# A change to a kernel

A Trainium2 kernel in Tile. Each change is traced through the code before it is run; then its result is given, and at the end why.

## The inputs

From the reference program:

~~~python
D_MODEL = 1024
BATCH = 1
SEQ = 1024
DEPTH = 1
ML_WIDTH = D_MODEL
ML_HEADS = 4
ML_HEAD_DIM = ML_WIDTH // ML_HEADS
ML_CHUNK = 128
CONV_WIDTH = 5
DA_WIDTH = D_MODEL
DA_HEADS = 8
DA_V_DIM = DA_WIDTH // DA_HEADS
DA_QK_DIM = DA_V_DIM // 2
Q_BLOCK = 128
ROPE_THETA = 10000.0
NORM_EPS = 1e-6
SEG_SIZES = (ML_WIDTH,) * 5 + (4 * ML_HEADS,) + (DA_WIDTH,) * 4 + (D_MODEL,) * 2
PROJ_WIDTH = sum(SEG_SIZES)
kernel_name = "hybrid_mlstm_diffattn_gated_block"
_drawn_inputs = setup_inputs
def setup_inputs(seed: int = 0) -> dict:
    key = jax.random.key(seed)
    ks = jax.random.split(key, 14)
    f32 = jnp.float32
    x = jax.random.normal(ks[0], (BATCH, SEQ, D_MODEL), f32)
    positions = (jnp.arange(SEQ, dtype=jnp.int32)[None, :]
                 + jax.random.randint(ks[1], (BATCH, 1), 0, 1024, dtype=jnp.int32))
    norm_g = 1.0 + 0.02 * jax.random.normal(ks[2], (DEPTH, D_MODEL), f32)
    w_in = jax.random.normal(ks[3], (DEPTH, D_MODEL, PROJ_WIDTH), f32) * D_MODEL ** -0.5
    zeros_h = jnp.zeros((ML_HEADS,), f32)
    f_off = jnp.linspace(3.0, 6.0, ML_HEADS, dtype=f32)
    gate_offsets = jnp.stack([zeros_h, f_off, zeros_h, f_off])
    ml_gate_b = 0.1 * jax.random.normal(ks[4], (DEPTH, 4, ML_HEADS), f32) + gate_offsets[None]
    ml_conv_w = jax.random.normal(ks[5], (DEPTH, CONV_WIDTH, 2 * ML_WIDTH), f32) * CONV_WIDTH ** -0.5
    ml_norm_g = 1.0 + 0.02 * jax.random.normal(ks[6], (DEPTH, ML_HEADS, ML_HEAD_DIM), f32)
    da_lambda = 0.1 * jax.random.normal(ks[7], (DEPTH, 4, DA_QK_DIM), f32)
    da_subln_g = 1.0 + 0.02 * jax.random.normal(ks[8], (DEPTH, DA_V_DIM), f32)
    gate_b = 0.02 * jax.random.normal(ks[9], (DEPTH, 2, D_MODEL), f32)
    w_branch_a = jax.random.normal(ks[10], (DEPTH, ML_WIDTH, D_MODEL), f32) * ML_WIDTH ** -0.5
    w_branch_b = jax.random.normal(ks[11], (DEPTH, DA_WIDTH, D_MODEL), f32) * DA_WIDTH ** -0.5
    w_out = jax.random.normal(ks[12], (DEPTH, D_MODEL, D_MODEL), f32) * D_MODEL ** -0.5
    final_g = 1.0 + 0.02 * jax.random.normal(ks[13], (D_MODEL,), f32)
    return {"x": x, "positions": positions, "norm_g": norm_g, "w_in": w_in,
            "ml_gate_b": ml_gate_b, "ml_conv_w": ml_conv_w, "ml_norm_g": ml_norm_g,
            "da_lambda": da_lambda, "da_subln_g": da_subln_g, "gate_b": gate_b,
            "w_branch_a": w_branch_a, "w_branch_b": w_branch_b, "w_out": w_out,
            "final_g": final_g}
def setup_inputs(seed=0):
    import zlib
    import numpy as np
    out = dict(_drawn_inputs(seed))
    spreads = {}
    factors = {'norm_g': 4.497, 'ml_norm_g': 8.0, 'da_subln_g': 8.0, 'gate_b': 8.0, 'final_g': 2.741}
    for name, (base, spread) in spreads.items():
        noise = np.random.default_rng([zlib.crc32(name.encode()), seed]).standard_normal(out[name].shape)
        drawn = base * np.exp(spread * noise) if base else spread * noise
        out[name] = __import__('jax').numpy.asarray(drawn.astype(out[name].dtype))
    for name, factor in factors.items():
        out[name] = (out[name] * factor).astype(out[name].dtype)
    return out
~~~

## The kernel

This version passes the check below. Parts that the changes do not touch are left out, as marked.

~~~python
import numpy as np
import concourse.bass as bass
import concourse.tile as tile
from concourse import mybir
from concourse.masks import make_identity
F32 = mybir.dt.float32
F32R = mybir.dt.float32r
I32 = mybir.dt.int32
AF = mybir.ActivationFunctionType
ALU = mybir.AluOpType
AX = mybir.AxisListType
S = 1024
D = 1024
EPS = 1e-6
NH_A, DH = 4, 256
NH_B = 8
L = 256
NC = S // L
NB = L // 128
# ... lines 20 to 29 left out
FILL = (1, 0, 0, 0, 0, 0, 0, 2)
MM = 0.214
TP = 0.109
LAG = dict(Th=2.2, Sh=3.2, PVh=3.7, Mh=8.1, Fh=5.0, qk=14.0, T=6.8, PV=3.7, M=4.5, F=0.4, TTh=1.9, TT=3.2, POh=1.6,
           PO=1.7, Wh=0.3, W=2.0, STh=2.1, ST=4.9, th=1.8, t=4.1, aq=9.0, outh=6.6, out=14.0, G=18.9)
class Unit:
    __slots__ = ("cost", "fn", "keys", "tag", "hold", "name", "after", "lane")
    def __init__(self, cost, fn, keys=(), tag=None, hold=0.0, name=None, after=(), lane=0):
        self.cost, self.fn, self.keys = cost, fn, keys
        self.tag, self.hold, self.name, self.after, self.lane = tag, hold, name, after, lane
# ... lines 40 to 61 left out
    def add(self, *units):
        for u in units:
            self.put(u)
    def weave(self, *lists):
        lanes = {}
        for i, un in enumerate(lists):
            total, c = sum(u.cost for u in un) or 1.0, 0.0
            for u in un:
                lanes.setdefault((i, u.lane), []).append((c / total, u))
                c += u.cost
        self.coming = {u.name for un in lists for u in un if u.name}
        heads = list(lanes.values())
        while heads:
            best = min(heads, key=lambda l: (max(self.ready(l[0][1]), self.now), l[0][0]))
            u = best.pop(0)[1]
            self.put(u)
            self.coming.discard(u.name)
            heads = [l for l in heads if l]
class Block:
# ... lines 81 to 86 left out
        self.ml, self.opening = False, True
        for n in ("w1", "w2", "wy", "wr"):
            setattr(self, n, _Late(self, "_" + n))
        self.gc = {}
# ... lines 91 to 94 left out
    def tr(self, out, in_):
        k = in_.shape[0]
        self.t.transpose(out, in_, self.ident[0:k, 0:k])
    def rsqrt(self, pool, ssq, scale, bias, name, bufs=1):
        shp = list(ssq.shape)
        t = lambda n: pool.tile(shp, F32, name=f"{name}_{n}", tag=f"rsq{n}{shp[1]}", bufs=bufs)
        val, y, w = t("v"), t("y"), t("w")
        if isinstance(bias, float):
            self.v.tensor_scalar(out=val, in0=ssq, scalar1=scale, scalar2=bias, op0=ALU.mult, op1=ALU.add)
        else:
            self.v.scalar_tensor_tensor(out=val, in0=ssq, scalar=scale, in1=bias, op0=ALU.mult, op1=ALU.add)
        self.p.tensor_tensor(out=y, in0=val, in1=self.mhalf[:, 0:shp[1]], op=ALU.pow)
        self.v.tensor_tensor(out=w, in0=y, in1=y, op=ALU.mult)
        self.v.tensor_tensor(out=w, in0=w, in1=val, op=ALU.mult)
        self.v.tensor_scalar(out=w, in0=w, scalar1=-0.5, scalar2=1.5, op0=ALU.mult, op1=ALU.add)
        self.v.tensor_tensor(out=y, in0=y, in1=w, op=ALU.mult)
        return y
# ... lines 112 to 123 left out
        elif key[0] in ("av", "bv"):
# ... lines 125 to 171 left out
        for seg, i in self.pairs[p]:
# ... lines 173 to 178 left out
        _, p, f = key
# ... lines 180 to 186 left out
        H, Lo = t[:, 0:4], t[:, 4:8]
        lo, hi = slice(0, 4), slice(4, 8)
# ... lines 189 to 213 left out
    def pair_units(self, p, sink):
        v, a = self.v, self.a
        B = lambda half, o: (self.hH[half][:, o:o + 4], self.hL[half][:, o:o + 4])
        T = lambda i: (self.TH[i], self.TL[i])
# ... lines 218 to 253 left out
    def oz_sink(self, i0):
        v, a, box = self.v, self.a, {}
        def sink(i, j, ps, rest):
# ... lines 257 to 263 left out
            else:
                th = self.s0.tile([128, 512], F32, name="tz", tag="tz", bufs=2)
# ... lines 266 to 274 left out
    def conv_sink(self, seg, n):
        v, a, p, box = self.v, self.a, self.p, {}
        def sink(i, j, ps, rest):
# ... lines 278 to 286 left out
            base = (0 if seg == "aq" else 8) + 2 * n + i
            w = lambda j: self.conv[:, j * 16 + base:j * 16 + base + 1]
            y = self.big("y")[:, 0:S]
            for half in range(2):
                o = half * 512
                acc = self.bank("T")
                th = self.s0.tile([128, 512], F32, name="tz", tag="tz", bufs=2)
# ... lines 294 to 300 left out
    def run(self, units):
        order = []
# ... lines 303 to 306 left out
        last = {}
# ... lines 308 to 310 left out
        nxt = 0
        for i, u in enumerate(units):
            if u.keys:
                need = max(order.index(k) for k in u.keys) + 1
                room = lambda k: sum(1 if x[0] == "sw" else 2 for x in self.wt) + (1 if k[0] == "sw" else 2) <= 6
                while nxt < len(order) and (order[nxt][0] != "sw" or hasattr(self, "_s0")) and (nxt < need or nxt <= need + (4 if order[nxt][0] == "sw" else 1) and room(order[nxt])):
                    self.load_w(order[nxt])
                    nxt += 1
            u.fn()
            for k in u.keys:
                if last[k] == i:
                    del self.wt[k]
    PIECES = 8
    def proj(self, key, half, done, H=None, name=None):
        box = {}
        step = 24 // self.PIECES
        def piece(i):
            if i == 0:
                box["ps"] = self.psA.tile([128, 512], F32, name="pj", tag="pj", bufs=2)
            ps, (wH, wL) = box["ps"], self.wt[key]
            rows = H or (lambda k: (self.hH[half][:, k, :], self.hL[half][:, k, :]))
            for n in range(i * step, (i + 1) * step):
                k, m = n // 3, n % 3
                rH, rL = rows(k)
                l, r = ((wH, rH), (wH, rL), (wL, rH))[m]
                self.t.matmul(ps, lhsT=l[:, k, :], rhs=r, start=(n == 0), stop=(n == 23))
            if i == self.PIECES - 1:
                done(ps)
# ... lines 339 to 345 stand in the diff
                box["ps"] = self.psA.tile([128, 2, 256], F32, name="pj", tag="pj", bufs=2)
            ps = box["ps"]
            i, kh, k0 = g // 4, (g // 2) % 2, 2 * (g % 2)
            wH, wL = (wide(x) for x in self.wt[(seg, n, kh)])
            s = 2 * s2 + i
            c = slice((s % 4) * 128, (s % 4) * 128 + 128)
            for k in range(k0, k0 + 2):
                hH, hL = (x[s // 4][:, 4 * kh + k, c] for x in (self.hH, self.hL))
                for m, (l, r) in enumerate(((hH, wH), (hL, wH), (hH, wL))):
                    self.t.matmul(ps[:, i, :], lhsT=l, rhs=r[:, k, :], start=(kh == 0 and k == 0 and m == 0),
                                  stop=(kh == 1 and k == 3 and m == 2))
# ... lines 357 to 363 stand in the diff
        A, q, cp = self.A, self.a, self.const
        self.posi = pool.tile([8, 128], I32, name="posi")
        q.dma_start(out=self.posi, in_=A["positions"].rearrange("o (t c) -> (o t) c", c=128))
        self.inv = pool.tile([128, 32], F32, name="inv")
        q.dma_start(out=self.inv, in_=A["inv_freq"].broadcast_to([128, 32]))
        self.gin = pool.tile([8, 128], F32, name="gin")
        q.dma_start(out=self.gin, in_=A["norm_g"].rearrange("o (t c) -> (o t) c", c=128))
    def load_rest(self, pool):
# ... lines 372 to 378 left out
        q.dma_start(out=self.lp, in_=A["da_lambda"].rearrange("o g c -> o (g c)").broadcast_to([128, 256])
# ... lines 380 to 382 left out
    def norm_gain(self):
        ps = self.bank("T")
        self.tr(ps[:, 0:8], self.gin)
        self.g_in = self.const.tile([128, 8], F32, name="g_in")
        self.v.tensor_copy(self.g_in, ps[:, 0:8])
    def params(self):
        v, cp = self.v, self.const
        ps = self.bank("T")
# ... lines 391 to 395 left out
        self.mlg = cp.tile([128, 8], F32, name="mlg")
# ... lines 397 to 406 left out
    def norm_x(self, pool, i):
        x = self.xs[i]
        ssq = pool.tile([128, 1], F32, name="ssqx", bufs=2)
        sq = pool.tile([128, D], F32, name="sq", tag="sq", bufs=2)
        self.a.activation(out=sq, in_=x, func=AF.Square, accum_out=ssq)
        rs = self.rsqrt(pool, ssq, 1.0 / D, EPS, f"rs{i}", bufs=2)
# ... lines 413 to 426 left out
        f, ps, g = self.f[k], self.xps[k + 4 * half], self.g_in[:, k + 4 * half:k + 4 * half + 1]
# ... lines 428 to 440 left out
        ps = self.bank("T")
# ... lines 442 to 467 left out
        ps = self.bank("T")
# ... lines 469 to 491 left out
    def waves(self, pool):
# ... lines 493 to 495 left out
        sn, cs = t3("sn"), t3("cs")
# ... lines 497 to 512 left out
        ps = self.bank("T")
# ... lines 514 to 516 left out
    def ml_gates(self):
        A, v, a, p, q = self.A, self.v, self.a, self.p, self.q
        cp, pool = self.const, self.w1
        X = {}
        def load():
            X["hm"] = hm = pool.tile([128, 8, DH], F32, name="gch", tag="hl", bufs=1)
            X["sm"] = sm = pool.tile([128, 2, S], F32, name="gsm", tag="kst", bufs=2)[:, 0]
            X["slots"] = [hm[0:64, i, 0:L] for i in range(8)]
            X["used"] = 0
# ... lines 526 to 530 left out
                X["ps"] = self.psA.tile([128, 512], F32, name="pj", tag="pj", bufs=2)
# ... lines 532 to 545 left out
        def rows():
# ... lines 547 to 578 left out
            gg = self.dram.tile([2, 4 * NC, L], F32, name="gg")
# ... lines 580 to 603 left out
        def weights():
            ig, x, nx, e, u, ln, iu, one = X["slots"]
# ... lines 606 to 644 left out
    def gate_units(self, seg, i):
        key = ("w_in", OFF[seg] + 128 * i)
        idx = (0 if seg == "ga" else 8) + i
        def done(half, ps):
            t = self.wpool.tile([128, 512], F32, name="gt", tag="gt")
            self.a.activation(out=t, in_=ps, func=AF.Tanh, scale=0.5, bias=self.gbh[:, idx:idx + 1])
            self.q.dma_start(out=self.tg[seg][i][:, half * 512:(half + 1) * 512], in_=t)
        return sum((self.proj(key, half, lambda ps, half=half: done(half, ps)) for half in range(2)), [])
    def da_proj(self, h, st):
# ... lines 654 to 663 left out
        def second(half, pb):
# ... lines 665 to 667 left out
            qH = w1.tile([128, 2, 512], F32R, name="qH", tag="qH", bufs=3)
            qL = w1.tile([128, 2, 512], F32R, name="qL", tag="qL", bufs=3)
# ... lines 670 to 683 left out
            for o in range(2):
                for x, y in ((qH, 0), (qL, 2)):
                    q.dma_start(out=fb(x[64 * o:64 * o + 64]), in_=dr[0:2, y:y + 2].rearrange("j c i s -> (c i) j s"))
        kz = ("w_in", OFF["bz"] + 128 * h)
        def zz(half, ps):
            st["g", half] = g = w1.tile([128, 512], F32, name="zg", tag="zg", bufs=2)
            a.activation(out=g, in_=ps, func=AF.Tanh, scale=0.5)
            v.scalar_tensor_tensor(out=g, in0=g, scalar=1.0, in1=ps, op0=ALU.add, op1=ALU.mult)
        qk = []
        for half in range(2):
# ... lines 694 to 696 left out
        for half in range(2):
            z[(half + 1) * self.PIECES - 1].after = ((("G", h - 1, half), LAG["G"]),)
        return qk, z
    def da_v(self, n, sts):
        a, v, w1 = self.a, self.v, self.w1
        def done(s2, ps):
            for i, st in enumerate(sts):
                if s2 == 0:
                    st["v"] = tuple(w1.tile([128, 8, 128], F32R, name=f"v{x}", tag=f"v{x}", bufs=3) for x in "HL")
                vH, vL = (x[:, 2 * s2:2 * s2 + 2, :] for x in st["v"])
                src = ps[:, :, 128 * i:128 * i + 128]
# ... lines 708 to 719 stand in the diff
            if t == 0 and j == 0:
                st["Z"] = w1.tile([128, 2, 8], F32, name="Z", tag="Z", bufs=2)
                st["ms"] = w1.tile([128, 8], F32, name="ms", tag="ms", bufs=2)
                st["att"] = w1.tile([128, S], F32, name="att", tag="att", bufs=1)
            qH, qL = st["q", t // 4]
            c = slice((t % 4) * 128, (t % 4) * 128 + 128)
            Z = st["Z"]
            ps = self.bank("S", (128, S))
            for x, first in ((qH, True), (qL, False)):
                for kh in range(2):
                    o = slice(kh * 512, (kh + 1) * 512)
# ... lines 731 to 733 left out
            e = w1.tile([128, S], F32, name=f"e{j}", tag=f"e{j}", bufs=2 if j == 0 else 1)
            a.activation(out=e, in_=ps, func=AF.Exp, bias=nm[:, 0:1], accum_out=Z[:, j, t:t + 1])
# ... lines 736 to 743 left out
        def transposes(t, g):
            pt = st["p", t]
            s = slice((t % 2) * 128, (t % 2) * 128 + 128)
            if t % 2 == 0:
                st["pT", t // 2, g] = (w1.tile([128, 4, 256], F32R, name="pH", tag="pH", bufs=2),
                                       w1.tile([128, 4, 256], F32R, name="pL", tag="pL", bufs=2))
            pH, pL = st["pT", t // 2, g]
            ps = self.bank("T", (128, 4, 128))
            for i in range(4):
                self.tr(ps[:, i, :], pt[:, (4 * g + i) * 128:(4 * g + i + 1) * 128])
            a.copy(pH[:, :, s], ps)
            v.tensor_tensor(out=pL[:, :, s], in0=ps, in1=pH[:, :, s].bitcast(F32), op=ALU.subtract)
        def pv(t2, g):
            vH, vL = st["v"]
            if g == 0:
                st["pv"] = self.bank("PV")
            ps = st["pv"]
            pH, pL = st.pop(("pT", t2, g))
            for i in range(4):
                k = 4 * g + i
                for m, (l, r) in enumerate(((vH, pH), (vH, pL), (vL, pH))):
                    self.t.matmul(ps[:, 0:256], lhsT=l[:, k, :], rhs=r[:, i, :], start=(k == 0 and m == 0), stop=(k == 7 and m == 2))
            if g == 1:
                a.copy(st["att"][:, t2 * 256:(t2 + 1) * 256], ps[:, 0:256])
        def squares(t2):
            pt = self.bank("PV")
# ... lines 770 to 776 left out
            if t2 == 3:
# ... lines 778 to 780 left out
                rs = self.rsqrt(w1, st["ms"], 1.0 / 128.0, zz, "rb")
# ... lines 782 to 786 left out
        def finish():
            rs = st["rs"]
# ... lines 789 to 800 left out
        def scale(half):
            g = st["g", half]
            v.scalar_tensor_tensor(out=g, in0=g, scalar=self.subln, in1=st["rb"], op0=ALU.mult, op1=ALU.mult)
            q.dma_start(out=self.yb[h][:, half * 512:(half + 1) * 512], in_=g)
            if half == 0:
                st["rb"] = w1.tile([128, 512], F32, name="rb", tag="rb", bufs=1)
                spread(1)
        return dict(
            S=lambda t, j: Unit(4 * MM, lambda: scores(t, j), tag="S", hold=LAG["Sh"], name=("S", h, t, j), after=((("qk", h), LAG["qk"]),)),
            T=lambda t, g: Unit(4 * TP, lambda: transposes(t, g), tag="T", hold=LAG["Th"], name=("T", h, t, g),
                                after=((("S", h, t, 1), LAG["T"]),)),
            PV=lambda t2, g: Unit(12 * TP, lambda: pv(t2, g), tag="PV" if g == 0 else None, hold=LAG["PVh"], name=("PV", h, t2, g),
                                  after=((("T", h, 2 * t2 + 1, g), LAG["PV"]),)),
            M=lambda t2: Unit(2 * TP, lambda: squares(t2), tag="PV", hold=LAG["Mh"], name=("M", h, t2),
                              after=((("PV", h, t2, 1), LAG["M"]), (("z", h if t2 == 3 else -1), 0.0))),
            G=lambda half: Unit(0.0, lambda: scale(half), name=("G", h, half)),
            F=lambda: Unit(TP, finish, tag="PV", hold=LAG["Fh"], after=((("M", h, 3), LAG["F"]),)))
    @staticmethod
    def da_cycle(cur, prev, t):
        before = cur if t > 0 else prev
        un = []
        if cur:
            un.append(cur["S"](t, 0))
        own = cur if t >= 4 else prev
        if own and t % 2 == 0:
            un.append(own["M"]((t // 2 - 2) % 4))
        if prev and t in (4, 5):
            un.append(prev["G"](t - 4))
        own = cur if t >= 3 else prev
# ... lines 830 to 832 left out
        if before:
            un.append(before["T"]((t - 1) % 8, 0))
        if cur:
            un.append(cur["S"](t, 1))
        if prev and t == 3:
            un.append(prev["F"]())
# ... lines 839 to 894 stand in the diff
            both = 0 < c < NC - 1
            if both and d == 0:
                pt = loc["kn"][:, c - 1]
            else:
# ... lines 899 to 909 stand in the diff
                a.mul(kH[:, b, :], pt[:, b], w)
                v.scalar_tensor_tensor(out=kL[:, b, :], in0=pt[:, b], scalar=w, in1=kH[:, b, :].bitcast(F32),
# ... lines 912 to 918 stand in the diff
            if i == 0:
                loc["C", d, to] = prev if d == 0 and prev is not None else \
                    w2.tile([128, 2, DH + 2], F32, name=f"C{d}", tag=f"C{d}", bufs=1 if d == 0 else 3)
            C = loc["C", d, to]
            ps = self.bank("T")
# ... lines 924 to 931 stand in the diff
            else:
                v.scalar_tensor_tensor(out=C[:, i, :], in0=prev[:, i, :], scalar=self.dec[:, d, row(c):row(c) + 1],
                                       in1=ps[:, 0:DH + 2], op0=ALU.mult, op1=ALU.add)
        def split(c):
            for d in range(2):
                if (d, c) in ((0, 0), (1, NC - 1)):
                    continue
                C = loc["C", d, c]
# ... lines 940 to 971 stand in the diff
            loc["S", tt] = (Ws, den)
        def t_tile(tt):
# ... lines 974 to 982 stand in the diff
                CH, CL = loc["CS", d]
                pairs = []
                for i in range(2):
# ... lines 986 to 994 stand in the diff
            qn = t2("qn")
            v.tensor_tensor(out=qn[:, ds], in0=inter[:, ds, DH], in1=si[:, ds], op=ALU.mult)
            v.tensor_tensor(out=den[:, ds], in0=den[:, ds], in1=qn[:, ds], op=ALU.add)
            v.scalar_tensor_tensor(out=den, in0=den, scalar=-1.0, in1=den, op0=ALU.mult, op1=ALU.max)
            v.tensor_tensor(out=den, in0=den, in1=gc["emt"][:, row(c), b, :], op=ALU.max)
            r = t2("rr")
# ... lines 1001 to 1020 stand in the diff
            for i in range(NB):
                self.tr(pt[:, i, :], Wc[:, i * 128:(i + 1) * 128])
# ... lines 1023 to 1096 stand in the diff
        h, l = slot("H"), slot("L")
        self.a.copy(h, raw)
        self.v.tensor_tensor(out=l, in0=raw, in1=h.bitcast(F32), op=ALU.subtract)
        return h, l
    def slot(self, which, dt=F32R):
        pool, bufs = {"yb": (self.wy, 16), "mb": (self.wy, 8), "r": (self.wr, 16)}[which]
        return pool.tile([128, S], dt, name="sl_" + which, tag=which, bufs=bufs)
    def mix_units(self, seg, st):
        v, a, p, q = self.v, self.a, self.p, self.q
        def start(i):
            t = self.wy.tile([128, S], F32, name="tgl", tag="tgl", bufs=2)
            q.dma_start(out=t, in_=self.tg[seg][i])
            st["tg"] = t
            if seg == "gb":
# ... lines 1111 to 1114 left out
        def done(i, half, ps):
            c = slice(half * 512, (half + 1) * 512)
            t, m = st["tg"][:, c], st["m", i][:, c]
            if seg == "gb":
                v.scalar_tensor_tensor(out=m, in0=t, scalar=1.0, in1=ps, op0=ALU.add, op1=ALU.mult)
                return
            v.scalar_tensor_tensor(out=t, in0=t, scalar=1.0, in1=ps, op0=ALU.add, op1=ALU.mult)
            v.tensor_tensor(out=m, in0=m, in1=t, op=ALU.add)
            H, Lo = st["mix", i]
            a.mul(H[:, c], m, 0.5)
            v.scalar_tensor_tensor(out=Lo[:, c], in0=m, scalar=0.5, in1=H[:, c].bitcast(F32), op0=ALU.mult, op1=ALU.subtract)
        w = "w_branch_b" if seg == "gb" else "w_branch_a"
        un = []
# ... lines 1128 to 1134 left out
    def load_wo(self, k, st, which):
        row = self.A["w_out"][0][k * 128:(k + 1) * 128, :]
# ... lines 1137 to 1148 left out
    def out_units(self, st):
# ... lines 1150 to 1153 left out
        def load(t):
            x = self.wy.tile([128, D], F32, name="xr", tag="tgl", bufs=2)
            q.dma_start(out=x, in_=A["x"][0][t * 128:(t + 1) * 128, :])
            st["x", t] = x
            st["ssq", t] = self.wy.tile([128, 3], F32, name="ssqo", tag="ssqo", bufs=2)
        cuts = lambda t: (0, 512, 1024) if t < 7 else (0, 512, 768, 1024)
        def piece(t, i, g):
# ... lines 1161 to 1166 left out
                st["ps"] = self.psA.tile([128, 512], F32, name="pj", tag="pj", bufs=2)
# ... lines 1168 to 1174 left out
            x, ssq = st["x", t], st["ssq", t]
            v.tensor_tensor(out=x[:, c], in0=ps, in1=x[:, c], op=ALU.add)
            sq = self.wy.tile([128, D], F32, name="sqo", tag="yraw", bufs=2)
# ... lines 1178 to 1186 left out
            if i == n - 1:
                rs = self.rsqrt(self.wy, ssq[:, i:i + 1], 1.0 / D, st["part"], "ro")
# ... lines 1189 to 1193 left out
        un = [Unit(0.0, begin), Unit(0.0, lambda: load(0))]
# ... lines 1195 to 1198 left out
    def build(self):
        tc = self.tc
        opened = {}
        def enter(name, attr, **k):
            def f():
                cm = tc.tile_pool(name=name, bufs=1, reuse_waits="tile", **k)
                setattr(self, "_" + attr, cm.__enter__())
                setattr(self, attr, _Late(self, "_" + attr))
                opened[name] = cm
            setattr(self, attr, _Late(self, "_" + attr))
            return Unit(0.0, f)
        def banks(name, **b):
            e = enter(name, "psB", space=bass.MemoryType.PSUM)
            return Unit(0.0, lambda: (setattr(self, "banks", b), e.fn()))
        def leave(*names):
            return Unit(0.0, lambda: [opened.pop(name).__exit__(None, None, None) for name in names])
        do = lambda f, cost=0.0: Unit(cost, f)
        pool = lambda *x, **k: tc.tile_pool(*x, **k)
        with pool(name="const", bufs=1) as self.const, \
                pool(name="dram", bufs=1, space=bass.MemoryType.DRAM) as self.dram, \
                pool(name="psA", bufs=1, space=bass.MemoryType.PSUM) as self.psA, \
                pool(name="wts", bufs=1) as wp, \
                tc.manual_schedule(engines={mybir.EngineType.PE}):
            self.wpool = _Pool(wp, dict(raw=2, wH=3, wL=3, gt=1))
            dt = lambda n: [self.dram.tile([128, S], F32, name=f"{n}{i}") for i in range(8)]
# ... lines 1224 to 1230 stand in the diff
                    self.pairs.append(((seg, 2 * n), (seg, 2 * n + 1)))
                    sinks.append(self.conv_sink(seg, n))
                    self.pairs.append((("ao", 2 * n + i), ("az", 2 * n + i)))
                    sinks.append(self.oz_sink(2 * n + i))
            self.ident = self.const.tile([128, 128], F32, name="ident")
# ... lines 1236 to 1238 left out
            gq = [("gb", i) for i in range(8)] + [("ga", i) for i in range(8)]
            fill = lambda m: sum((self.gate_units(*gq.pop(0)) for _ in range(m)), [])
# ... lines 1241 to 1258 left out
            stm = [dict() for _ in range(NH_A)]
# ... lines 1260 to 1267 left out
            w.add(do(lambda: [self.first_part(self.p0, j) for j in range(8)]))
            w.add(do(lambda: ([self.norm_x(self.p0, i) for i in range(4, 8)], self.params())))
            tx = [do(lambda k=k: self.transpose_x(k), 4 * TP) for k in (0, 4, 1, 5, 2, 6, 3, 7)]
            w.add(*g0[:k], *g1[:k], *tx)
            w.add(*g2[:k], *g0[k:], *g1[k:], do(lambda: (self.waves(self.p0), self.lam(self.p0))), *g2[k:])
            w.add(*[do(lambda i=i, g=g: self.tables(i, g), 4 * TP) for i in range(2) for g in range(2)])
            w.add(do(lambda: setattr(self, "opening", False)), leave("p0"), enter("s0", "s0", side="right"), *g3)
            for i in range(len(self.pairs)):
                w.add(*self.pair_units(i, sinks[i]))
            w.add(leave("ps0", "s0", "tf"), enter("w1", "w1", side="right"), banks("ps1", S=2, T=1, PV=1))
            w.banks.update(S=2)
# ... lines 1279 to 1281 left out
            prev = None
            for h in range(NH_B):
                cur = self.da_parts(h, sts[h])
                main = sum((self.da_cycle(cur, prev, t) for t in range(8)), [])
                ahead = qk[h + 1] if h + 1 < NH_B else []
                if h + 1 == NH_B:
                    gl, gmm, late = self.ml_gates()
                    nxt = gl + fill(1) + gmm + z[h] + fill(FILL[h] - 1)
                elif h % 2 == 1:
                    nxt = ahead + self.da_v((h + 1) // 2, sts[h + 1:h + 3]) + fill(FILL[h])
                else:
                    nxt = z[h - 1] + ahead + fill(FILL[h]) + z[h] if h else ahead + fill(FILL[0])
# ... lines 1294 to 1311 stand in the diff
            w.add(do(lambda: setattr(self, "ml", False)), leave("ps2", "w2"), enter("wy", "wy", side="right"))
            yb = lambda x: self.slot("yb")
            loads = [do(lambda k=k: st3.__setitem__(("gb", k), self.load_y(self.yb, k, yb)), 1.0) for k in range(8)]
            w.weave(loads, rest[cut:])
            w.add(leave("h"), enter("wr", "wr"))
            passB = self.mix_units("gb", st3)
            r = lambda x: self.slot("r")
            loads = [do(lambda k=k: st3.__setitem__(("ga", k), self.load_y(self.ya, k, r)), 1.0) for k in range(4)]
            w.add(*passB[:len(passB) // 2])
            w.weave(loads, passB[len(passB) // 2:])
            w.add(*[do(lambda k=k: st3.__setitem__(("ga", k), self.load_y(self.ya, k, yb))) for k in range(4, 8)])
            passA = self.mix_units("ga", st3)
            loads = [do(lambda k=k: self.load_wo(k, st3, "yb"), 1.0) for k in range(3)]
            k = len(passA) // 2
            w.add(*passA[:k])
            w.weave(loads, passA[k:2 * k - 2 * self.PIECES])
            w.add(*[do(lambda k=k: self.load_wo(k, st3, "w")) for k in (3, 4)])
            w.add(*passA[2 * k - 2 * self.PIECES:])
            w.add(*[do(lambda k=k: self.load_wo(k, st3, "r")) for k in (5, 6, 7)])
# ... lines 1331 to 1336 left out
        self.pool, self.bufs = pool, bufs
    def tile(self, shape, dt, name=None, tag=None):
        return self.pool.tile(shape, dt, name=name, tag=tag, bufs=self.bufs[tag])
# ... lines 1340 to 1342 left out
    def tile(self, *x, **k):
        return getattr(self.owner, self.attr).tile(*x, **k)
# ... lines 1345 to 1351 left out
    def add(name, a):
        arrays[f"in_{name}_dram"] = a
        args[name] = nc.dram_tensor(f"in_{name}_dram", a.shape, mybir.dt.from_np(a.dtype), kind="ExternalInput").ap()
# ... lines 1355 to 1362 left out
~~~

## The check

Each version is built for the chip and then run in the instruction-level simulator with its race detector on. The run must end, and the outputs must be finite and agree with the reference within bounds. A version can fail by a data race, a semaphore race, a deadlock, NaN or inf, wrong values, a read of memory that it has not written, or a refusal by the build. The simulator fills memory that was never written with NaN and refuses most reads of bytes that still belong to an earlier tile. Tile gives a tile its slot at its first write; tiles of one tag take their slots in the order in which the code first writes them, while other ready work may be reordered; a deadlock over slots is found when the kernel is built.

## Change 1, to the kernel above

~~~diff
--- before.py
+++ after.py
@@ -339,7 +339,7 @@
         un = [Unit(MM * step, lambda i=i: piece(i), (key,)) for i in range(self.PIECES)]
         un[-1].name = name
         return un
-    def v_units(self, seg, n, done, after=()):
+    def v_units(self, seg, n, done, after=(), order=(0, 1, 2, 3)):
         box = {}
         def piece(s2, g):
             if g == 0:
@@ -357,7 +357,7 @@
             if g == 7:
                 done(s2, ps)
         return [Unit(6 * TP, lambda s2=s2, g=g: piece(s2, g), ((seg, n, (g // 2) % 2),), after=after)
-                for s2 in range(4) for g in range(8)]
+                for s2 in order for g in range(8)]
     def bank(self, tag, shape=(128, 512)):
         return self.psB.tile(list(shape), F32, name=tag, tag=tag, bufs=self.banks[tag])
     def load_small(self, pool):
@@ -708,12 +708,6 @@
                 a.copy(vH, src)
                 v.tensor_tensor(out=vL, in0=src, in1=vH.bitcast(F32), op=ALU.subtract)
         return self.v_units("bv", n, done, ((("PV", 2 * n - 2, 3, 1), 0.0),))
-    def ml_v(self, n):
-        def done(s2, ps):
-            t = self.wpool.tile([128, 512], F32, name="vt", tag="gt").rearrange("p (k e) -> p k e", k=2)
-            self.a.copy(t, ps)
-            self.q.dma_start(out=self.vd[n][:, 2 * s2:2 * s2 + 2, :], in_=t)
-        return self.v_units("av", n, done)
     def da_parts(self, h, st):
         v, a, p, q, w1 = self.v, self.a, self.p, self.q, self.w1
         def scores(t, j):
@@ -839,56 +833,32 @@
         if before:
             un.append(before["T"]((t - 1) % 8, 1))
         return un
-    def ml_loads(self, n, st):
-        v, a, p, q, w2 = self.v, self.a, self.p, self.q, self.w2
-        def fetch_k():
-            st["kf"] = [w2.tile([128, S], F32, name="kf", tag="kf", bufs=2) for _ in range(2)]
-            for i in range(2):
-                q.dma_start(out=st["kf"][i], in_=self.cd["ak"][2 * n + i])
-        def fetch_v(half):
-            st["vf"] = w2.tile([128, 4, DH], F32, name="vf", tag="vf", bufs=1)
-            q.dma_start(out=st["vf"], in_=self.vd[n][:, 4 * half:4 * half + 4])
-        def fetch_q():
-            st["qf"] = [w2.tile([128, S], F32, name="qf", tag="gq", bufs=2) for _ in range(2)]
-            for i in range(2):
-                q.dma_start(out=st["qf"][i], in_=self.cd["aq"][2 * n + i])
-        def split_v():
-            st["v"] = vH, vL = tuple(w2.tile([128, 8, DH + 2], F32R, name=f"v{x}", tag=f"v{x}", bufs=1) for x in "HL")
-            p.memset(vH[:, :, DH:DH + 2].bitcast(F32), 1.0)
-            p.memset(vL[:, :, DH:DH + 2].bitcast(F32), 0.0)
-            for s2 in (3, 2, 1, 0):
-                o = lambda x: x[:, 2 * s2:2 * s2 + 2, 0:DH]
-                if s2 == 1:
-                    fetch_v(0)
-                f = st["vf"][:, 2 * (s2 % 2):2 * (s2 % 2) + 2]
-                a.copy(o(vH), f)
-                v.tensor_tensor(out=o(vL), in0=f, in1=o(vH).bitcast(F32), op=ALU.subtract)
-        def split_qk(seg):
-            f = st[seg[1] + "f"]
-            H, Lo = st[seg] = tuple(w2.tile([128, 2, S], F32R, name=f"{seg}{x}", tag=f"{seg}{x}", bufs=1) for x in "HL")
-            for i in range(2):
-                a.copy(H[:, i, :], f[i])
-                v.tensor_tensor(out=Lo[:, i, :], in0=f[i], in1=H[:, i, :].bitcast(F32), op=ALU.subtract)
-        def fetch_g():
-            st["g"] = [w2.tile([128, S], F32, name="gA", tag="gq", bufs=2) for _ in range(2)]
-            for i in range(2):
-                q.dma_start(out=st["g"][i], in_=self.gd_ml[2 * n + i])
-        do = lambda f, name=None: Unit(0.0, f, name=name)
-        return dict(k=do(fetch_k), vf=do(lambda: fetch_v(1)), q=do(fetch_q), v=do(split_v), sk=do(lambda: split_qk("ak")), sq=do(lambda: split_qk("aq")),
-                    g=do(fetch_g))
-    def ml_core(self, n, st):
+    def ml_head(self, n, st):
         v, a, p, q, w2 = self.v, self.a, self.p, self.q, self.w2
         gc = self.gc
         row = lambda c: n * NC + c
         loc = {}
-        def prep():
-            st["gb"] = []
+        low = lambda out, x, hi: v.tensor_tensor(out=out, in0=x, in1=hi.bitcast(F32), op=ALU.subtract)
+        def load(seg, c):
+            x = loc[seg, c] = w2.tile([128, 2, L], F32, name=seg + "f", tag=f"kf{c}" if seg == "ak" else "qf", bufs=1 if seg == "ak" else 2)
+            for i in range(2):
+                q.dma_start(out=x[:, i], in_=self.cd[seg][2 * n + i][:, c * L:(c + 1) * L])
+        def split_qk(seg, c):
+            x = loc[seg, c]
+            H, Lo = st[seg, c] = tuple(w2.tile([128, 2, L], F32R, name=seg + y, tag=f"{seg}{y}{c}", bufs=1) for y in "HL")
+            a.copy(H, x)
+            low(Lo, x, H)
+        def load_gb(c):
             for d in range(2):
-                t = w2.tile([128, S], F32, name=f"gb{d}", tag=f"gb{d}", bufs=1)
-                q.dma_start(out=t, in_=self.gg[d, n * NC:(n + 1) * NC, :].rearrange("(o c) t -> o (c t)", o=1)
-                            .broadcast_to([128, S]))
-                st["gb"].append(t)
-            st["ssq"] = w2.tile([128, 8], F32, name="ssq", tag="ssq", bufs=2)
+                t = loc["gb", d, c] = w2.tile([128, L], F32, name="gb", tag=f"gb{d}{c}", bufs=1)
+                q.dma_start(out=t, in_=self.gg[d, row(c):row(c) + 1, :].broadcast_to([128, L]))
+        def vv(c, ps):
+            k = c if n % 2 == 0 else (2, 1, 0, 4)[c]
+            H, Lo = st["v", c] = tuple(w2.tile([128, NB, DH + 2], F32R, name=f"v{y}", tag=f"v{y}{k}", bufs=1) for y in "HL")
+            p.memset(H[:, :, DH:DH + 2].bitcast(F32), 1.0)
+            p.memset(Lo[:, :, DH:DH + 2].bitcast(F32), 0.0)
+            a.copy(H[:, :, 0:DH], ps)
+            low(Lo[:, :, 0:DH], ps, H[:, :, 0:DH])
         def weigh(c, d):
             kH = w2.tile([128, NB, DH], F32R, name="kwH", tag="kwH", bufs=1)
             kL = w2.tile([128, NB, DH], F32R, name="kwL", tag="kwL", bufs=1)
@@ -899,11 +869,10 @@
                 pt = self.bank("T", (128, NB, DH))
                 for b in range(NB):
                     for i in range(2):
-                        s = c * L + b * 128
-                        self.tr(pt[:, b, i * 128:(i + 1) * 128], st["kf"][i][:, s:s + 128])
+                        self.tr(pt[:, b, i * 128:(i + 1) * 128], loc["ak", c][:, i, b * 128:(b + 1) * 128])
             if both and d == 1:
                 if c == NC - 2:
-                    loc["kn"] = w2.tile([128, NC - 2, NB, DH], F32, name="kn", tag="th", bufs=1)
+                    loc["kn"] = w2.tile([128, NC - 2, NB, DH], F32, name="kn", tag="kn", bufs=1)
                 a.copy(loc["kn"][:, c - 1], pt)
             for b in range(NB):
                 w = gc["ws"][:, row(c), b, d:d + 1]
@@ -912,7 +881,7 @@
                                        op0=ALU.mult, op1=ALU.subtract)
             loc["kw"] = (kH, kL)
         def state(c, d, i):
-            vH, vL = st["v"]
+            vH, vL = st["v", c]
             kH, kL = loc["kw"]
             to = c + 1 if d == 0 else c - 1
             prev = loc.get(("C", d, c))
@@ -924,8 +893,7 @@
             k = slice(i * 128, (i + 1) * 128)
             pairs = []
             for b in range(NB):
-                s = c * NB + b
-                pairs += [(kH[:, b, k], vH[:, s, :]), (kH[:, b, k], vL[:, s, :]), (kL[:, b, k], vH[:, s, :])]
+                pairs += [(kH[:, b, k], vH[:, b, :]), (kH[:, b, k], vL[:, b, :]), (kL[:, b, k], vH[:, b, :])]
             self.mm(ps[:, 0:DH + 2], pairs)
             if prev is None:
                 v.tensor_copy(C[:, i, :], ps[:, 0:DH + 2])
@@ -940,32 +908,26 @@
                 CH = w2.tile([128, 2, DH + 2], F32R, name=f"CH{d}", tag=f"CH{d}", bufs=1)
                 CL = w2.tile([128, 2, DH + 2], F32R, name=f"CL{d}", tag=f"CL{d}", bufs=1)
                 a.copy(CH, C)
-                v.tensor_tensor(out=CL, in0=C, in1=CH.bitcast(F32), op=ALU.subtract)
+                low(CL, C, CH)
                 loc["CS", d] = (CH, CL)
         def scores(tt):
             c, b = tt // NB, tt % NB
-            ts = slice(tt * 128, tt * 128 + 128)
-            qH, qL = st["aq"]
-            kH, kL = st["ak"]
+            ts = slice(b * 128, b * 128 + 128)
+            (qH, qL), (kH, kL) = st["aq", c], st["ak", c]
             S_ps = self.bank("SS")
-            cs = slice(c * L, (c + 1) * L)
             pairs = []
             for i in range(2):
-                pairs += [(qH[:, i, ts], kH[:, i, cs]), (qH[:, i, ts], kL[:, i, cs]), (qL[:, i, ts], kH[:, i, cs])]
+                pairs += [(qH[:, i, ts], kH[:, i, :]), (qH[:, i, ts], kL[:, i, :]), (qL[:, i, ts], kH[:, i, :])]
             self.mm(S_ps[:, 0:L], pairs)
             den = w2.tile([128, 2], F32, name="den", tag="den", bufs=3)
             Ws = []
             for d in range(2):
                 lo, hi = (0, (b + 1) * 128) if d == 0 else (b * 128, L)
                 W = w2.tile([128, L], F32, name=f"W{d}", tag=f"W{d}", bufs=2)
-                gb, negM = st["gb"][d][:, c * L:(c + 1) * L], gc["negM"][:, row(c), b, d:d + 1]
-                dg, rest = slice(b * 128, (b + 1) * 128), slice((1 - b) * 128, (2 - b) * 128)
                 sg = 1 if d == 0 else -1
-                p.affine_select(out=W[:, dg], in_=gb[:, dg], pattern=[[-sg, 128]], compare_op=ALU.is_ge, fill=-1.0e30, base=0,
-                                channel_multiplier=sg)
-                if hi - lo > 128:
-                    a.activation(out=W[:, rest], in_=gb[:, rest], func=AF.Exp, bias=negM)
-                a.activation(out=W[:, dg], in_=W[:, dg], func=AF.Exp, bias=negM)
+                p.affine_select(out=W[:, lo:hi], in_=loc["gb", d, c][:, lo:hi], pattern=[[-sg, hi - lo]], compare_op=ALU.is_ge,
+                                fill=-1.0e30, base=sg * (b * 128 - lo), channel_multiplier=sg)
+                a.activation(out=W[:, lo:hi], in_=W[:, lo:hi], func=AF.Exp, bias=gc["negM"][:, row(c), b, d:d + 1])
                 v.scalar_tensor_tensor(out=W[:, lo:hi], in0=S_ps[:, lo:hi], scalar=1.0 / 64.0, in1=W[:, lo:hi],
                                        op0=ALU.mult, op1=ALU.mult, accum_out=den[:, d:d + 1])
                 Ws.append(W)
@@ -974,9 +936,10 @@
             c, b = tt // NB, tt % NB
             if tt == 0:
                 st["h"] = []
-            st["h"].append(w2.tile([128, DH], F32, name="hm", tag="hm", bufs=9))
-            ts = slice(tt * 128, tt * 128 + 128)
-            qH, qL = st["aq"]
+                st["ssq"] = w2.tile([128, 8], F32, name="ssq", tag="ssq", bufs=2)
+            st["h"].append(w2.tile([128, DH], F32, name="hm", tag="hm", bufs=10))
+            ts = slice(b * 128, b * 128 + 128)
+            qH, qL = st["aq", c]
             dirs = [d for d in range(2) if (c > 0 if d == 0 else c < NC - 1)]
             inter = self.bank("I", (128, 2, 512))
             for d in dirs:
@@ -986,9 +949,6 @@
                     pairs += [(qH[:, i, ts], CH[:, i, :]), (qH[:, i, ts], CL[:, i, :]), (qL[:, i, ts], CH[:, i, :])]
                 self.mm(inter[:, d, 0:DH + 2], pairs)
             ds = slice(dirs[0], dirs[-1] + 1)
-            isb = w2.tile([128, 2, DH + 2], F32, name="isb", tag="isb", bufs=2)
-            a.copy(isb[:, ds], inter[:, ds, 0:DH + 2])
-            inter = isb
             Ws, den = loc.pop(("S", tt))
             si = gc["sint"][:, row(c), b, :]
             t2 = lambda nm: w2.tile([128, 2], F32, name=nm, tag=nm, bufs=2)
@@ -1001,20 +961,18 @@
             v.reciprocal(out=r, in_=den)
             al = t2("al")
             v.tensor_tensor(out=al, in0=r, in1=si, op=ALU.mult)
+            h = st["h"][tt]
+            d0 = dirs[0]
+            a.mul(h, inter[:, d0, 0:DH], al[:, d0:d0 + 1])
             dw = 1 if b == 0 else 0
             Wc = Ws[dw]
             v.tensor_scalar(out=Wc, in0=Wc, scalar1=r[:, dw:dw + 1], scalar2=None, op0=ALU.mult)
             dg = slice(b * 128, (b + 1) * 128)
             v.scalar_tensor_tensor(out=Wc[:, dg], in0=Ws[1 - dw][:, dg], scalar=r[:, 1 - dw:2 - dw], in1=Wc[:, dg],
                                    op0=ALU.mult, op1=ALU.add)
-            h = st["h"][tt]
-            d0 = dirs[0]
-            a.mul(h, inter[:, d0, 0:DH], al[:, d0:d0 + 1])
             for d in dirs[1:]:
                 v.scalar_tensor_tensor(out=h, in0=inter[:, d, 0:DH], scalar=al[:, d:d + 1], in1=h, op0=ALU.mult, op1=ALU.add)
             loc["W", tt] = Wc
-            if b == NB - 1 and c < NC - 1:
-                split(c + 1)
         def transposes(tt):
             Wc = loc.pop(("W", tt))
             pt = self.bank("T", (128, 4, 128))
@@ -1023,74 +981,96 @@
             WH = w2.tile([128, NB, 128], F32R, name="WH", tag="WH", bufs=2)
             WL = w2.tile([128, NB, 128], F32R, name="WL", tag="WL", bufs=2)
             a.copy(WH, pt[:, 0:NB])
-            v.tensor_tensor(out=WL, in0=pt[:, 0:NB], in1=WH.bitcast(F32), op=ALU.subtract)
+            low(WL, pt[:, 0:NB], WH)
             loc["WT", tt] = (WH, WL)
         def pv(tt):
-            vH, vL = st["v"]
+            vH, vL = st["v", tt // NB]
             WH, WL = loc.pop(("WT", tt))
-            s = tt // NB * NB
-            pairs = [(x[:, i, :], y[:, s + i, 0:DH]) for x, y in ((WH, vH), (WH, vL), (WL, vH)) for i in range(NB)]
+            pairs = [(x[:, i, :], y[:, i, 0:DH]) for x, y in ((WH, vH), (WH, vL), (WL, vH)) for i in range(NB)]
             o = self.bank("PO")[:, 0:DH]
             self.mm(o, pairs)
             h = st["h"][tt]
             v.tensor_tensor(out=h, in0=o, in1=h, op=ALU.add)
             a.activation(out=o, in_=h, func=AF.Square, accum_out=st["ssq"][:, tt:tt + 1])
             if tt == 7:
-                rs = self.rsqrt(w2, st["ssq"], 1.0 / DH, EPS, "rh")
-                for t in range(8):
-                    a.mul(st["h"][t], st["h"][t], rs[:, t:t + 1])
+                loc["rs"] = self.rsqrt(w2, st["ssq"], 1.0 / DH, EPS, "rh")
+        def scale(half):
+            for t in range(4 * half, 4 * half + 4):
+                a.mul(st["h"][t], st["h"][t], loc["rs"][:, t:t + 1])
+        def load_g(half):
+            for i in range(2):
+                st["g", i] = w2.tile([128, 512], F32, name="gA", tag="gA", bufs=2)
+                q.dma_start(out=st["g", i], in_=self.gd_ml[2 * n + i][:, half * 512:(half + 1) * 512])
         def out(i, half):
             ps = self.bank("T")
             for k in range(4):
                 self.tr(ps[:, k * 128:(k + 1) * 128], st["h"][4 * half + k][:, i * 128:(i + 1) * 128])
-            g = st["g"][i]
-            c = slice(half * 512, (half + 1) * 512)
-            v.scalar_tensor_tensor(out=g[:, c], in0=ps, scalar=self.mlg[:, 2 * n + i:2 * n + i + 1], in1=g[:, c],
-                                   op0=ALU.mult, op1=ALU.mult)
-            if half == 1:
-                q.dma_start(out=self.ya[2 * n + i], in_=g)
-        do = lambda f: Unit(0.0, f)
-        states = lambda c, d: [do(lambda: weigh(c, d))] + [do(lambda i=i: state(c, d, i)) for i in range(2)]
-        return dict(prep=do(prep), states=states, split=do(lambda: split(0)),
-                    S=lambda t: do(lambda: scores(t)), I=lambda t: do(lambda: t_tile(t)),
-                    T=lambda t: do(lambda: transposes(t)), P=lambda t: do(lambda: pv(t)),
-                    out=lambda half: [do(lambda i=i: out(i, half)) for i in range(2)])
-    def ml_units(self, cores, ld, other):
-        un = []
-        for n, x in enumerate(cores):
-            nxt, last = (cores[n + 1], ld[n + 1]) if n + 1 < len(cores) else (None, None)
-            back = cores[n - 1]["out"] if n else None
-            st = [x["states"](c, 1) for c in range(NC - 1, 0, -1)]
-            if n == 0:
-                un += [x["prep"], ld[0]["sk"], ld[0]["v"], ld[0]["sq"], *other(12), *st[0], *other(2)]
+            g = st["g", i]
+            v.scalar_tensor_tensor(out=g, in0=ps, scalar=self.mlg[:, 2 * n + i:2 * n + i + 1], in1=g, op0=ALU.mult, op1=ALU.mult)
+            q.dma_start(out=self.ya[2 * n + i][:, half * 512:(half + 1) * 512], in_=g)
+        do = lambda f, *x: Unit(0.0, lambda: f(*x))
+        step = lambda f: lambda *x: [do(f, *x)]
+        return dict(k=step(lambda c: load("ak", c)), q=step(lambda c: load("aq", c)), sk=step(lambda c: split_qk("ak", c)),
+                    sq=step(lambda c: split_qk("aq", c)), gb=step(load_gb), v=self.v_units("av", n, vv, order=(3, 2, 1, 0)),
+                    ST=lambda c, d: [do(weigh, c, d)] + [do(state, c, d, i) for i in range(2)], split=step(split), S=step(scores),
+                    I=step(t_tile), T=step(transposes), P=step(pv), scale=step(scale), g=step(load_g),
+                    O=lambda half: [do(out, i, half) for i in range(2)])
+    def ml_units(self, heads, gates):
+        x, un = heads[0], []
+        av = list(x["v"])
+        take = lambda n: [av.pop(0) for _ in range(n)]
+        for c in (3, 2, 1, 0):
+            un += x["k"](c)
+        un += x["gb"](0) + x["q"](0) + take(16) + x["ST"](3, 1) + x["sk"](0) + x["sq"](0) + take(8) + x["ST"](2, 1)
+        un += x["gb"](1) + x["q"](1) + x["gb"](2) + x["gb"](3) + take(8) + x["ST"](1, 1) + x["sk"](1) + x["sq"](1) + x["split"](0)
+        un += x["q"](2) + x["q"](3) + x["sk"](2) + x["sk"](3) + x["sq"](2)
+        un += gates[0:4] + x["S"](0)
+        gates = gates[4:]
+        prev = None
+        for n, x in enumerate(heads):
+            nx = heads[n + 1] if n + 1 < len(heads) else None
+            if nx:
+                other, gates = list(nx["v"]) + gates[0:4], gates[4:]
+                share = (5, 5, 5, 5, 4, 4, 4, 4)
             else:
-                un += st[0][1:] + other(1)
-            un += st[1] + other(1) + [x["S"](0)] + st[2] + other(1) + [x["split"]]
+                other, share = gates, (5, 5, 5, 5, 4, 4, 4, 0)
             for t in range(8):
-                c, b = t // NB, t % NB
-                if t:
-                    un.append(x["T"](t - 1))
-                un.append(x["I"](t))
-                if t == 1 and n:
-                    un += [ld[n - 1]["g"], *back(0), *back(1)]
-                if t == 2 and nxt:
-                    un += [last["k"], last["q"]]
-                if t:
-                    un.append(x["P"](t - 1))
-                if b == 0 and c < NC - 1:
-                    un += x["states"](c, 0)
+                y, u = (x, t - 1) if t else (prev, 7)
+                add = lambda c, *l: [un.extend(z) for z in l] if c else None
+                if t == 0:
+                    un += x["sq"](3)
+                if y:
+                    un += y["T"](u)
+                un += x["I"](t)
+                if y:
+                    un += y["P"](u)
+                if t == 0 and prev:
+                    un += prev["g"](0) + prev["scale"](0)
+                if t in (1, 2, 4):
+                    un += x["ST"]((1, 2, 4).index(t), 0)
+                if t in (1, 3, 5):
+                    un += x["split"]((t + 1) // 2)
+                if nx and t in (5, 6, 7):
+                    un += nx["ST"](8 - t, 1)
                 if t < 7:
-                    un.append(x["S"](t + 1))
-                un += other((5, 5, 5, 5, 6, 6, 0, 0)[t])
-                if t == 6 and nxt:
-                    un += [nxt["prep"], last["vf"], last["sk"]]
-            if nxt:
-                un.append(last["sq"])
-                un += nxt["states"](NC - 1, 1)[:1]
-            un += other(2) + [x["T"](7)] + other(2) + [x["P"](7)]
-            if nxt:
-                un += [last["v"]] + other(1)
-        return un
+                    un += x["S"](t + 1)
+                elif nx:
+                    un += nx["split"](0) + nx["S"](0)
+                m = share[t]
+                un, other = un + other[:m], other[m:]
+                if prev and t == 1:
+                    un += prev["O"](0) + prev["g"](1) + prev["scale"](1)
+                if prev and t == 3:
+                    un += prev["O"](1)
+                if nx:
+                    un += {1: nx["k"](3) + nx["gb"](0) + nx["q"](0), 2: nx["k"](0) + nx["k"](2) + nx["sq"](0),
+                           3: nx["sk"](0) + nx["k"](1) + nx["gb"](1) + nx["q"](1), 4: nx["sk"](1) + nx["sq"](1),
+                           5: nx["gb"](2) + nx["q"](2), 6: nx["sk"](2) + nx["sq"](2),
+                           7: nx["sk"](3) + nx["gb"](3) + nx["q"](3)}.get(t, [])
+            prev = x
+        m = len(other) // 2
+        un += other[:m] + prev["T"](7) + other[m:] + prev["g"](0) + prev["P"](7) + prev["scale"](0)
+        return un, prev["O"](0) + prev["g"](1) + prev["scale"](1) + prev["O"](1)
     def load_y(self, src, i, slot):
         raw = self.wy.tile([128, S], F32, name="yraw", tag="yraw", bufs=2)
         self.q.dma_start(out=raw, in_=src[i])
@@ -1224,7 +1204,6 @@
             self.tg = {"ga": dt("tga"), "gb": dt("tgb")}
             self.ya, self.yb, self.gd_ml = dt("ya"), dt("yb"), dt("gm")
             self.cd = {"aq": dt("cq"), "ak": dt("ck")}
-            self.vd = [self.dram.tile([128, 8, DH], F32, name=f"vd{i}") for i in range(NH_A)]
             self.pairs, sinks, self.praws, self.f = [], [], {}, {}
             for n in range(NH_A):
                 for i, seg in enumerate(("ak", "aq")):
@@ -1294,18 +1273,13 @@
                 w.weave(main, nxt)
                 prev = cur
             end = sum((self.da_cycle(None, prev, t) for t in range(6)), [])
-            w.weave(end[:-3], self.ml_v(0), late)
+            w.weave(end[:-3], fill(2), late)
             more, c = fill(1), self.PIECES // 2
             w.add(*more[:c], end[-3], *more[c:2 * c], end[-2], *more[2 * c:3 * c], end[-1], *more[3 * c:])
             w.add(leave("ps1", "w1", "tab"))
             w.add(enter("w2", "w2", side="right"), banks("ps2", T=2, SS=1, PO=1, I=1))
-            ld = [self.ml_loads(n, stm[n]) for n in range(NH_A)]
-            cores = [self.ml_core(n, stm[n]) for n in range(NH_A)]
-            g, c = fill(1), self.PIECES
-            stream = fill(1) + self.ml_v(1) + g[:c] + self.ml_v(2) + g[c:] + self.ml_v(3) + fill(2)
-            other = lambda n: [stream.pop(0) for _ in range(min(n, len(stream)))]
-            w.add(ld[0]["k"], ld[0]["vf"], ld[0]["q"], *self.ml_units(cores, ld, other), *stream)
-            late = [ld[-1]["g"], *cores[-1]["out"](0), *cores[-1]["out"](1)]
+            ml, late = self.ml_units([self.ml_head(n, stm[n]) for n in range(NH_A)], fill(3))
+            w.add(do(lambda: setattr(self, "ml", True)), *ml)
             rest = fill(len(gq))
             cut = len(rest) // 4
             w.weave(late, rest[:cut])
~~~

### Trace

1. The hunks in order.
   - `v_units` gains `order`, which sets only the sequence of `s2`.
   - `ml_v` goes, and with it the `vt` staging through `gt` and the `vd` DRAM tiles.
   - `ml_loads`/`ml_core` become `ml_head`. Tiles are per chunk: `kf{c}`, `qf` (2), `akH{c}`, `aqH{c}`, `gb{d}{c}`, `v{y}{k}`. `vv` evacuates `pj` straight to `v`.
   - `kn` gets its own tag.
   - `scores` uses one `affine_select` and one `Exp` per direction.
   - `t_tile` drops `isb` and reads `inter` in PSUM. `hm` goes from 9 to 10 slots.
   - `pv` leaves scaling to `scale(half)`. `gA` is [128, 512] with 2 slots.
   - `ml_units` is rewritten, interleaving the next head.
   - `build` drops `vd`, changes the fills and sets `self.ml`.

2. PSUM. `T=2, SS=1, PO=1` take 4 banks, `I` as (128, 2, 512) takes 2, and `pj` takes 2: 8 in all, as before.

3. SBUF of `w2` per partition.
   - New tiles: v 10×2064, kf 8192, qf 4096, ak and aq 32768, gb 8192, kw 4096, kn 4096, C 8256, CH/CL 8256, W 4096, hm 10240, WH/WL 4096, gA 4096. The total is about 121120.
   - Old: v 16512, kf 8192, vf 4096, gq 8192, ak/aq 32768, gb 8192, kw 4096, kn 4096, C 8256, CH/CL 8256, W 4096, hm 9216, WH/WL 4096, isb 4128. The total is about 124192.
   - The small tiles are alike, so the pool shrinks by about 3 KB.

4. Could a `v` slot be rewritten while its head still needs it, stalling PE for ever? `k = c if n % 2 == 0 else (2, 1, 0, 4)[c]`.
   - Going from head 0 to 1, c=3 takes fresh tag 4, c=2 takes tag 0 (old c=0), c=1 takes tag 1 (old c=1), and c=0 takes tag 2 (old c=2).
   - Shares 5,5,5,5,4,4,4,4 put the last pieces of `order=(3, 2, 1, 0)`, units 7, 15, 23 and 31, at t=1, 3, 4 and 6.
   - Old c=0 is last read by `pv(1)` at t=2, old c=1 by `pv(3)` early in t=4, and old c=2 by `pv(5)` early in t=6. State reads come at t=1, 2 and 4. Each precedes the rewrite in PE order.
   - Head 1 to 2: c=3 takes tag 3, last read by head 0's `pv(7)` at t=0 of head 1, before t=1. Tag 2 is head 1's c=0, and tag 0 its c=2. Head 2 to 3 repeats the first case.

5. Does an open gate tile starve `pj`? `gates[0:4]` runs pieces 0 to 3 of a half before head 0, and pieces 4 to 7 come only after 32 value units. One of two `pj` slots stays open meanwhile.
   - The four value tiles then pass through the other slot. Slots come from a free pool, and each value tile is evacuated by `vv`, whose destinations step 4 shows free. Progress does not need the open tile.
   - The open accumulation lies in another bank, so the value groups' `start` does not touch its bits; the Trainium skill's PSUM page limits a first matmul's clearing to its own bank.
   - The same pattern recurs in head 2. The gate count is 48 = 4 + 3×4 + 32, and the last shares sum to 32.

6. Weight slots: `wH=3, wL=3`. Live keys are the gate's one and two of `av`. `last` frees an `av` pair when its final unit runs, before the next head's pair is needed. `load_w` itself is left out, as is whatever reads `self.ml`; neither is guessed.

7. Loads of the next head against the current one.
   - `kf3` at t=1: old readers are the split and `weigh(3,1)`, both over. `kf0` and `kf2` at t=2 follow `weigh(0,0)` at t=1. `kf1` comes at t=3.
   - `sk(0)` at t=3: scores 0 and 1 are at the previous t=7 and t=0. `sk(1)` at t=4: scores 2 and 3 at t=1, 2. `sk(2)` at t=6: scores 4 and 5 at t=3, 4. `sk(3)` at t=7: scores 6 and 7 at t=5, 6.
   - `sq(0)` at t=2 follows `I(1)`. `sq(1)` at t=4 follows `I(3)`. `sq(2)` at t=6 follows `I(5)`. `sq(3)` at the next t=0 follows `I(7)` and precedes `S(6)` at t=5.
   - `gb` 0 to 3 come at t=1, 3, 5, 7, and the last old scores of each chunk at t=0, 2, 4, 6.
   - `qf` alternates q, sq with two slots. Head 0 issues q2 and q3 after `sq(0)` and `sq(1)`. All close by order.

8. States. `ST(3,1)`, `ST(2,1)`, `ST(1,1)` of the next head fall at t=5, 6, 7, after their `kf` loads (t=1, 2, 3) and values (t=1, 3, 4).
   - `C1` with 3 slots: old tiles are last read by `split(2)` at t=3. `kn`: old last read at t=4 by `weigh(2,0)`, new write at t=6.
   - `C0` is updated in place: `split(1)` at t=1 precedes `state(1,0)` at t=2, `split(2)` at t=3 precedes t=4, and `split(3)` comes at t=5.
   - `CH1` of the next head at t=7 follows `I(5)`. Each `split` precedes the `I` of its chunk.

9. `hm` with 10 slots. Next head `I(0)` and `I(1)` take 9 and 10. `I(2)` at t=2 needs old h0, released by `O(0)` at t=1. `O(0)` needs `scale(0)`, emitted at t=0 after `P(7)` sets `loc["rs"]`. `O(1)` at t=3 frees the rest. `gA`: `g(1)` follows `O(0)`, so two slots suffice. The tail emits `P(7)` before `scale(0)`, and `late` keeps its order.

10. Mask values. Does the merged select mask correctly? d=0, b=1: base 128, 128+p−j ≥ 0, so j ≤ 128+p. d=0, b=0: base 0 over 128 columns. d=1, b=0: base 0, j ≥ p over 256. d=1, b=1: lo=128, base 0. All match, with fill −1e30 placed before `Exp`. GpSimd touches SBUF only.

11. Operand legality. `qn` and the final add take one PSUM input and one SBUF input; `vv`'s `low` likewise. ScalarE and VectorE both read `inter`'s bank, which the Trainium skill's PSUM page calls a collision if simultaneous; Tile orders accesses of one bank by two engines. `inter` is written by PE in `dirs` only, and only those slices are read. For c=0, `h` starts from d=1.

12. `W` (2 slots): `T(t)` runs before `S(t+2)`, also across heads, where `T(7)` precedes the next `S(1)`. `den` has 3. Value columns DH to DH+1 are memset before use.

13. Weighing. The riskiest access is `vv`'s write of c=1 at t=4, whose slot is freed by `pv(3)` in that same step; `un += y["P"](u)` ahead of `other[:m]` closes it. The open gate tile rests on the free pool. No failing line was found, so a clean run is forecast, with residual doubt about the unseen loader and scheduler.

Verdict before the run: it passes the check (chance of passing: 85 in 100).

### Result

The version passed the check. It also gave the right result on a Trainium2 chip.

## Why change 1 passed

A near version deadlocked:

~~~text
DeadlockException: Deadlock detected!
Tile vH_11010 (needed by I-11012, InstMemset from kernel.py::858) is waiting for a slot of tag 'vH0' of pool 'w2' (bufs=1); all of that tag's slots are held by vH_10719.
Tile vL_11011 (needed by I-11013, InstMemset from kernel.py::859) is waiting for a slot of tag 'vL0' of pool 'w2' (bufs=1); all of that tag's slots are held by vL_10720.
Tile vH_11241 (needed by I-11243, InstMemset from kernel.py::858) is waiting for a slot of tag 'vH1' of pool 'w2' (bufs=1); all of that tag's slots are held by vH_10612.
[cut]
~~~

From that version to this one:

~~~diff
--- before.py
+++ after.py
@@ -854,5 +854,5 @@
                 q.dma_start(out=t, in_=self.gg[d, row(c):row(c) + 1, :].broadcast_to([128, L]))
         def vv(c, ps):
-            k = c if n % 2 == 0 else NC - 1 - c
+            k = c if n % 2 == 0 else (2, 1, 0, 4)[c]
             H, Lo = st["v", c] = tuple(w2.tile([128, NB, DH + 2], F32R, name=f"v{y}", tag=f"v{y}{k}", bufs=1) for y in "HL")
             p.memset(H[:, :, DH:DH + 2].bitcast(F32), 1.0)
~~~

The tightest place is `vv`, which runs inside the current head's steps and writes the next head's values into one-slot tags `v{y}{k}`. PE keeps written order, and the shares 5,5,5,5,4,4,4,4 put the evacuations (units 7, 15, 23, 31) at t=1, 3, 4 and 6. The old chunks 0, 1 and 2 are last read by `pv(1)`, `pv(3)` and `pv(5)`, at t=2, 4 and 6.

With `(2, 1, 0, 4)[c]`, c=3 takes fresh tag 4 at t=1. Then c=2 takes tag 0 at t=3, c=1 takes tag 1 at t=4, and c=0 takes tag 2 at t=6. `un += y["P"](u)` stands ahead of `other[:m]`, so each old reader is already issued. Later heads find tags 3 and 4 freed by `pv(7)` at t=0.

In the near version `NC - 1 - c` sent c=3 to tag 0 at t=1, before `pv(1)`. This fits the memset for `vH_11010` waiting on `vH_10719`; the wait for `vH1` is c=2 behind old c=1. Likely, since the printed lines of the message, which is cut, do not name PE or `pj`: the open gate tile holds one `pj` slot and unevacuated c=3 the other, so unit 8 blocks PE before `pv(1)`.

The rule, that a one-slot tag's holder must be released by work not stuck behind the new write, comes from the message and the code.

The trace in hindsight. The forecast was right. Step 4 decided it: it mapped the odd and even heads' chunks to tags and set the last `pv` read against the step of the rewrite, and its step numbers recount correctly. Step 5 supplies the other half, the `pj` slot held open by the unfinished gate group. The space totals 121120 and 124192 and the loads, states and masks of steps 7 to 10 also recount.

Step 4 slips in one place: head 2 to 3 does not quite repeat the first case, because tag 4 is no longer fresh; head 1's c=3 holds it until `pv(7)` at t=0 of head 2, still before the rewrite at t=1. Step 6 rested on the left-out loader, and step 5 partly on how slots are handed out; the pass settles that neither deadlocks at the build. The message bears out that the `v` tags were the critical ones.

To carry over. When a change interleaves the next head's writes into one-slot tags with the current head's reads, set each tag's new write against its old holder's last read in the in-order PE stream, counting PSUM slots that an unfinished group keeps occupied.
